# A change to a kernel

A Trainium2 kernel in Tile. Each change is traced through the code before it is run; then its result is given, and at the end why.

## The inputs

From the reference program:

~~~python
D_MODEL = 1024
BATCH = 1
SEQ = 256
DEPTH = 1
CHUNK = 64
N_LEFT_CHUNKS = 8
BAND = (N_LEFT_CHUNKS + 1) * CHUNK
D_MIX = D_MODEL
D_ATTN = D_MIX // 2
HEAD_DIM = 64
N_HEADS = D_ATTN // HEAD_DIM
D_POOL = D_MIX - D_ATTN
POOL_WINDOWS = (2, 4, 8, 16)
N_POOL_GROUPS = len(POOL_WINDOWS)
POOL_GROUP_DIM = D_POOL // N_POOL_GROUPS
REL_CLIP = 128
N_REL = 2 * REL_CLIP + 1
D_FF = 2816
D_IN = 3 * D_ATTN + D_POOL
EPS = 1e-6
NEG_INF = -1e30
DEPTH_2 = 2
N_MIXERS = 4
BLOCK_Q = 128
LN_EPS = 1e-5
RMS_EPS = 1e-6
DN_ALPHA = (2 * DEPTH_2) ** 0.25
DN_BETA = (8 * DEPTH_2) ** -0.25
ROPE_THETA = 500000.0
ROPE_FRACTION = 4
FOX_HEADS = 8
FOX_HEAD_DIM = D_MODEL // FOX_HEADS
DSA_HEADS = 8
DSA_HEAD_DIM = D_MODEL // DSA_HEADS
DSA_ROPE_DIM = DSA_HEAD_DIM // ROPE_FRACTION
DSA_NOPE_DIM = DSA_HEAD_DIM - DSA_ROPE_DIM
DSA_KV_RANK = 128
IDX_HEADS = 8
IDX_DIM = 64
IDX_ROPE_DIM = IDX_DIM // ROPE_FRACTION
TOPK_MAX = 256
RWKV_HEAD_DIM = 64
RWKV_HEADS = D_MODEL // RWKV_HEAD_DIM
def setup_inputs(seed=0):
    out = dict(first_inputs(seed))
    for name, value in second_inputs(seed + 1).items():
        if name != "x":
            out[name + "_2"] = value
    return out
def setup_inputs(seed=0):
    import zlib
    import numpy as np
    out = dict(_drawn_inputs(seed))
    spreads = {}
    factors = {'q_norm': 5.716, 'k_norm': 6.284, 'dsa_kv_norm_g_2': 8.0}
    for name, (base, spread) in spreads.items():
        noise = np.random.default_rng([zlib.crc32(name.encode()), seed]).standard_normal(out[name].shape)
        drawn = base * np.exp(spread * noise) if base else spread * noise
        out[name] = jnp.asarray(drawn.astype(out[name].dtype))
    for name, factor in factors.items():
        out[name] = (out[name] * factor).astype(out[name].dtype)
    return out
~~~

## The kernel

This version passes the check below. Parts that the changes do not touch are left out, as marked.

~~~python
import heapq
from contextlib import ExitStack
import numpy as np
import concourse.bass as bass
import concourse.tile as tile
from concourse import mybir
from concourse._compat import with_exitstack
F32 = mybir.dt.float32
F32R = mybir.dt.float32r
BF16 = mybir.dt.bfloat16
AF = mybir.ActivationFunctionType
ALU = mybir.AluOpType
AX = mybir.AxisListType
P = 128
S = 256
D = 1024
DFF = 2816
KT = D // P
FT = DFF // P
UK = 2
EPS = 1e-6
LN_EPS = 1e-5
ALPHA = 4 ** 0.25
NEG = -1e30
MARK = -3e38
SC128 = 128 ** -0.5
N_W = 8
N_RAW = 4
N_WARM = 28
X_AT = (3, 5)
AHEAD = 8
FFN_CH = [(512 * j, min(512, DFF - 512 * j)) for j in range((DFF + 511) // 512)]
MIX_CH = [(1536, 512), (512, 512), (0, 512), (1024, 512)]
FOX_CH = [("fox", 1024, 512), ("fox", 1536, 512), ("fox_fv", 0, 344),
# ... lines 35 to 37 left out
DSA_CH = [(0, 372), (372, 372),
          (0, 512), (512, 512), (1768, 512), (2280, 512)]
def unit_list():
    u = []
    def block(m, c0, w, k0=0, k1=KT, n=None):
        n = n or (UK * (512 // w) if 512 % w == 0 else UK)
        for k in range(k0, k1, n):
            u.append((m, k, min(n, k1 - k), c0, w))
    def ffn(i):
        for c0, w in FFN_CH:
            block(f"gate{i}", c0, w, n=1 if i == 1 and c0 == 0 else None)
            block(f"up{i}", c0, w)
        for n in range(2):
            block(f"down{i}", 512 * n, 512, 0, FT)
# ... lines 52 to 62 left out
    for i, (c0, w) in enumerate(DSA_CH):
        block("dsa_idx" if i < 2 else "dsa", c0, w)
    for n in range(2):
        block("dsa_out", 512 * n, 512)
    return u
UNITS = unit_list()
_GAIN = {"ffn1": 0, "mix": 8, "ffn2": 16, "final": 24, "q": 32, "k": 33, "pool": 34}
N_GAIN = 38
DUE = {
    "ffn_T": 9.5,
    "ffn_x": 3.0,
    "mix_T": 9.32,
    "mix_pool1": 1.21,
    "mix_pool2": 1.49,
    "mix_s": (0.5, 0.55, 3.0),
    "mix_pv": 1.0,
    "mix_pv2": 4.74,
    "mix_x": 2.5,
    "fox_T": 1.57,
    "fox_cum": 4.07,
    "fox_pv2": 3.2,
    "fox_x": (5.21, 6.0),
    "out_T": 2.04,
    "dsa_idx": 3.93,
    "dsa_isc": (4.17, 0.39, 10.61),
    "dsa_qT": 6.31,
    "dsa_ql": (1.0, 2.0),
    "dsa_pv2": 1.64,
    "dsa_uv": 10.62,
    "fox_s": (2.04, 2.43, 0.8, 2.8, 6.38, 6.5),
    "fox_pv": (4.5, 5.0, 5.54, 5.0, 6.0, 8.95),
    "dsa_s": (4.23, 2.5, 0.8, 1.01, 4.5, 6.12),
    "dsa_pv": (4.0, 4.0, 5.0, 5.0, 5.01, 5.05),
}
GROUPS = [(0, 0), (0, 1), (1, 0), (1, 1), (1, 2), (1, 3)]
class Kern:
    def __init__(self, ctx, tc, A):
        self.tc, self.nc, self.A, self.ctx = tc, tc.nc, A, ctx
        pool = lambda name, **k: ctx.enter_context(tc.tile_pool(name=name, bufs=1, **k))
        self.cp = pool("const")
        self.wp = pool("w")
        self.xp = pool("x")
        self.ps = pool("ps", space=bass.MemoryType.PSUM)
        self.dp = pool("d", space=bass.MemoryType.DRAM)
        self.now = 0.0
        self.heap, self.fired, self.blocked = [], set(), {}
        self.seq = 0
        self.n_dma = self.n_split = self.used = 0
# ... lines 111 to 113 left out
        for (_, _, nk, _, w) in UNITS:
            self.off.append(off)
            off += P * nk * w
    def later(self, us, fn):
        self.seq += 1
        heapq.heappush(self.heap, (self.now + us, self.seq, fn))
    def when(self, keys, us, fn):
        keys = [k for k in keys if k not in self.fired]
        if not keys:
            self.later(us, fn)
        else:
            self.blocked.setdefault(keys[0], []).append((keys[1:], us, fn))
    def fire(self, key):
        self.fired.add(key)
        for keys, us, fn in self.blocked.pop(key, ()):
            self.when(keys, us, fn)
    def pump(self):
        while self.heap and self.heap[0][0] <= self.now:
            heapq.heappop(self.heap)[2]()
    def drain(self):
        while self.heap:
            due, _, fn = heapq.heappop(self.heap)
            self.now = max(self.now, due)
            fn()
    def mm(self, out, a, b, start, stop, passes=4):
        self.nc.tensor.matmul(out, a, b, start=start, stop=stop)
        n = 1
        for s in b.shape[1:]:
            n *= s
        self.now += max(passes * n / 2400.0, 0.053) + 0.003
    def mm3(self, out, a, b, start, stop, ai=slice(None), bi=slice(None)):
        (ah, al), (bh, bl) = a, b
        self.mm(out, al[ai], bh[bi], start, False, 1)
        self.mm(out, ah[ai], bl[bi], False, False, 1)
        self.mm(out, ah[ai], bh[bi], False, stop, 1)
    def tr(self, out, a):
        p = a.shape[0]
        self.nc.tensor.transpose(out, a, self.ident[:p, :p])
        self.now += 0.109
    def bank(self, tag, dt=F32):
        return self.ps.tile([P, 512], dt, name=tag, tag=tag, bufs={"mm": 4, "tr": 2, "sc": 2}[tag])
    def prefetch(self, splits):
        nc = self.nc
        for _ in range(splits):
            if self.n_split < min(len(UNITS), self.used + AHEAD):
# ... lines 159 to 162 left out
                hi = self.wp.tile([P, UK * 512], F32R, name="whi", tag="whi", bufs=N_W)
                lo = self.wp.tile([P, UK * 512], F32R, name="wlo", tag="wlo", bufs=N_W)
                m = nk * w
                nc.scalar.copy(hi[:, :m], raw[:, :m])
                nc.vector.tensor_sub(lo[:, :m], raw[:, :m], hi[:, :m].bitcast(F32))
                self.W[i] = (hi[:, :m].rearrange("p (k n) -> p k n", k=nk),
# ... lines 169 to 171 left out
    def load(self, upto):
        while self.n_dma <= min(upto, len(UNITS) - 1):
            i = self.n_dma
            m = UNITS[i][2] * UNITS[i][4]
            raw = self.wp.tile([P, UK * 512], F32, name="raw", tag="raw", bufs=N_RAW)
            w = self.A["w"]
            self.nc.sync.dma_start(out=raw[:, :m], in_=bass.AP(
                tensor=w.tensor, offset=w.offset + self.off[i], ap=[[m, P], [1, m]]))
            self.raw[i] = raw
            self.n_dma += 1
    def half(self, acc, lhs, i, first, last, kbase=0, cols=None):
        if i not in self.W:
            self.prefetch(i + 1 - self.n_split)
        hi, lo = self.W[i]
        _, k0, nk, _, w = UNITS[i]
        xh, xl = lhs
        for k in range(nk):
            kk = k0 - kbase + k
            c = cols or slice(0, w)
            o = acc[:, 0:c.stop - c.start]
            self.mm(o, xh[:, kk, :], hi[:, k, c], first and k == 0, False, 1)
# ... lines 193 to 195 left out
    def done(self, n):
        self.used = n
    def split_psum(self, hi, lo, src, scale=None):
        nc = self.nc
        if scale is None:
            nc.scalar.copy(hi, src)
            nc.vector.tensor_sub(lo, src, hi.bitcast(F32))
            return
        n = src.shape[1]
        xg = self.xp.tile([P, n, P], F32, name="xg", tag="xg", bufs=2)
        nc.vector.tensor_tensor(xg, src, scale[:, 0:n, None].to_broadcast([P, n, P]), op=ALU.mult)
        nc.scalar.copy(hi, xg)
        nc.vector.tensor_sub(lo, xg, hi.bitcast(F32))
    def parts(self, pool, shape, name, tags=None):
        return tuple(pool.tile(shape, F32R, name=name + c, tag=tags[i] if tags else name + c)
                     for i, c in enumerate("hl"))
    def split_scaled(self, dst, src, f):
        hi, lo = dst
        self.nc.scalar.activation(hi, src, AF.Copy, scale=f)
        self.nc.vector.scalar_tensor_tensor(lo, src, f, hi.bitcast(F32), op0=ALU.mult, op1=ALU.subtract)
    def new_xT(self, t):
        self.xT[t] = tuple(self.xp.tile([P, KT, P], F32R, name=f"x{c}{t}", tag=f"x{c}{t}")
                           for c in "hl")
    def open_xT(self, t):
        self.new_xT(t)
        self.fire((self.stage, "open", t))
    def put_T(self, dst, t, src, k0, n, scale=None):
        ps = self.bank("tr")
        for k in range(n):
            self.tr(ps[:, k * P:(k + 1) * P], src[:, k * P:(k + 1) * P])
        v = ps[:, :n * P].rearrange("p (k q) -> p k q", k=n)
        hi, lo = dst
        self.split_psum(hi[:, k0:k0 + n, :], lo[:, k0:k0 + n, :], v, scale)
    def regroup(self, dst, src):
        m = src.shape[2]
        d = self.dp.tile([4, 4, 32, 256], F32, name="d", tag="d", bufs=4)[:, :, :, 0:m]
        for a in range(4):
            self.nc.gpsimd.dma_start(out=d[a].rearrange("b i m -> i b m"), in_=src[32 * a:32 * a + 32])
        self.nc.gpsimd.dma_start(out=dst, in_=d.rearrange("a b i m -> (b i) a m"))
    def x_T(self, t, half, gain=None):
        if half == 0:
            self.new_xT(t)
        g = None if gain is None else self.gain[:, gain + 4 * half:gain + 4 * half + 4]
        self.put_T(self.xT[t], t, self.x[t][:, 512 * half:512 * half + 512], 4 * half, 4, g)
    def pow(self, out, a, e=-0.5):
        self.nc.gpsimd.tensor_tensor(out, a, self.mhalf[:, 0:1].to_broadcast(list(a.shape)), op=ALU.pow)
    def small(self, name, n=1, bufs=2):
        return self.cp.tile([P, n], F32, name=name, tag=name, bufs=bufs)
    def rstd(self, t, src=None, n=D, eps=EPS):
        nc = self.nc
        src = self.x[t] if src is None else src
        sq = self.xp.tile([P, D], BF16, name="sq", tag="sq", bufs=1)
        ss = self.small(f"ss{t}")
        nc.scalar.activation(sq[:, :n], src, AF.Square, accum_out=ss)
        ms = self.small(f"ms{t}")
        nc.vector.tensor_scalar(ms, ss, 1.0 / n, eps, op0=ALU.mult, op1=ALU.add)
        r = self.small(f"rs{t}")
        self.pow(r, ms)
        return r
    def first_x(self, k, t, gain):
        hi, lo = self.xT[t]
        g = self.gain[:, gain + k:gain + k + 1]
        src = self.xin[:, k, t * P:(t + 1) * P]
        self.nc.scalar.activation(hi[:, k, :], src, AF.Copy, scale=g)
        self.nc.vector.scalar_tensor_tensor(lo[:, k, :], src, g, hi[:, k, :].bitcast(F32), op0=ALU.mult, op1=ALU.subtract)
# ... lines 261 to 305 left out
    def ffn(self, u, gain, next_gain):
        nc, tc = self.nc, self.tc
        with tc.tile_pool(name="ffn", bufs=1, reuse_waits="tile") as pool:
            hT = [tuple(pool.tile([P, FT, P], F32R, name=f"h{c}{t}") for c in "hl") for t in range(2)]
            rs = [None, None]
            hr, qr = [None, None], [None, None]
            def put_h(j, n, hd):
                for t in range(2):
                    hi, lo = (d[:, 4 * j:4 * j + n, :].rearrange("p c (a j) -> p c a j", a=4) for d in hT[t])
                    v = hd[:, :, t * 32 * n:(t + 1) * 32 * n].rearrange("p a (c j) -> p c a j", c=n)
                    self.split_psum(hi, lo, v)
            if u == 0:
                self.xin = pool.tile([P, KT, S], F32, name="xin")
                self.start(gain)
            for j, (c0, w) in enumerate(FFN_CH):
# ... lines 321 to 325 left out
                for t, acc in gen:
# ... lines 327 to 331 left out
                    th = pool.tile([P, 512], F32, name="th", bufs=2)
                    nc.scalar.activation(th[:, :w], acc[:, :w], AF.Tanh, scale=hr[t])
                    a[t] = pool.tile([P, 512], F32, name="a", bufs=3)
# ... lines 335 to 340 left out
                hb = pool.tile([P, 4, 256], F32, name="hb", bufs=2)
                for t, acc in self.chunk(u, nu):
                    h = pool.tile([P, 512], F32, name="h", bufs=2)
# ... lines 344 to 349 left out
                hd = pool.tile([P, 4, 256], F32, name="hd", bufs=2)
# ... lines 351 to 369 left out
    def softmax_part(self, pool, s, nh, nk, l, col):
        nc = self.nc
        m = self.small("nmax", 4, bufs=4)
        nc.vector.tensor_reduce(m[:, :nh], s, AX.X, ALU.max, negate=True)
        for h in range(nh):
            nc.scalar.activation(s[:, h, :], s[:, h, :], AF.Exp, bias=m[:, h:h + 1],
                                 accum_out=l[:, col + h:col + h + 1])
    def p_T(self, pool, s, nh, nk, split=False):
        ps = self.bank("tr")
        if split:
# ... lines 380 to 384 left out
            out = tuple(pool.tile([P, n, nh * P], F32R, name="pT" + c, bufs=2) for c in "hl")
# ... lines 386 to 391 left out
        out = pool.tile([P, 512], F32, name="pT", bufs=2)
# ... lines 393 to 395 left out
    def mixer(self, u, gain, next_gain):
        self.stage = "mix"
        nc, tc, A = self.nc, self.tc, self.A
        with tc.tile_pool(name="mix", bufs=1, reuse_waits="tile") as pool:
            B = pool.tile([P, 8, S], F32, name="B")
            nc.sync.dma_start(out=B, in_=A["bias"])
            nc.gpsimd.memset(B[0:64, :, 192:256], NEG)
            ac = pool.tile([P, 4 * 272], F32, name="ac")
# ... lines 404 to 407 left out
            pw = pool.tile([P, 4, P], F32, name="pw")
            nc.sync.dma_start(out=pw, in_=A["pool_w"])
            kT, qT = (pool.tile([P, 4, P], F32, name=n) for n in ("kT", "qT"))
            kTs, qTs = self.parts(pool, [P, 4, S], "kTs"), self.parts(pool, [P, 4, P], "qTs")
            v = [pool.tile([P, 512], F32, name=f"v{t}") for t in range(2)]
            uu = [pool.tile([P, 512], F32, name=f"u{t}") for t in range(2)]
            rs = [None, None]
            def qk_norm(acc, t, whole, part, g, scale):
                sq = pool.tile([P, 8, 64], F32, name="hsq", bufs=2)
# ... lines 417 to 426 left out
                kn = pool.tile([P, 8, 64], F32, name="kn", bufs=2)
                nc.vector.tensor_tensor(kn, yv, f[:, :, None].to_broadcast([P, 8, 64]), op=ALU.mult)
                def go():
                    ps = self.bank("tr")
                    knf = kn.rearrange("p h d -> p (h d)")
                    for i in range(4):
                        self.tr(ps[:, i * P:(i + 1) * P], knf[:, i * P:(i + 1) * P])
                    gc, pv_ = self.gain[:, g:g + 1], ps.rearrange("p (i q) -> p i q", i=4)
                    if t == 0:
                        nc.scalar.activation(whole, pv_, AF.Copy, scale=gc)
                    if part is not None:
                        self.split_scaled(part, pv_, gc)
                    self.fire(("mix", "T", g, t))
                self.later(DUE["mix_T"], go)
            def scores(t, b):
# ... lines 442 to 450 left out
                for e in range(2):
                    s = pool.tile([P, nh, nk], F32, name="s", bufs=6)
# ... lines 453 to 462 left out
            def pv(t, b, e, s, nh, nk):
                pT = self.p_T(pool, s, nh, nk)
                self.later(DUE["mix_pv2"], lambda: pv2(t, b, e, pT, nh, nk))
            def pv2(t, b, e, pT, nh, nk):
                if b == e == 0:
                    aT[t] = self.bank("sc").rearrange("p (i q) -> p i q", i=4)
                for i in range(nh):
                    j = nh * b + i
                    for k in range(nk // P):
                        self.mm(aT[t][64 * e:64 * e + 64, j, :], v[k][:, 128 * j + 64 * e:128 * j + 64 * e + 64],
                                pT[:, i, k, :], k == 0, k == nk // P - 1)
                if e == 1 and nh * (b + 1) == 4:
                    self.split_psum(*oT[t, "a"], aT[t])
            dT = {}
            def pool1(t):
                ps = self.bank("tr").rearrange("p (g q) -> p g q", g=4)
                for g in range(4):
                    c = slice(g * P, (g + 1) * P)
                    self.mm(ps[:, g, :], uu[t][:, c], (A11 if t else A00)[:, g, :], True, not t)
                    if t:
                        self.mm(ps[:, g, 0:16], uu[0][:, c], A01[:, g, :], False, True)
                dT[t] = pool.tile([P, 4, P], F32, name="dT", bufs=2)
                nc.scalar.copy(dT[t], ps)
                self.later(DUE["mix_pool2"], lambda: pool2(t))
            def pool2(t):
                ps = self.bank("tr").rearrange("p (g q) -> p g q", g=4)
                for g in range(4):
                    self.mm(ps[:, g, :], pw[:, g, :], dT[t][:, g, :], True, True)
                self.split_psum(*oT[t, "p"], ps, self.gain[:, _GAIN["pool"]:_GAIN["pool"] + 4])
            oT = {(t, c): tuple(pool.tile([P, 4, P], F32R, name=f"o{c}{t}{i}") for i in range(2))
                  for t in range(2) for c in "ap"}
            for t, acc in self.chunk(u, 4, gain):
                rs[t] = self.rstd(t)
                nc.scalar.activation(uu[t], acc, AF.Copy, scale=rs[t])
                self.later(DUE["mix_pool1"], lambda t=t: pool1(t))
            u += 4
            for t, acc in self.chunk(u, 4):
                qk_norm(acc, t, kT, [d[:, :, t * P:(t + 1) * P] for d in kTs], _GAIN["k"], 1.0)
            u += 4
            for t, acc in self.chunk(u, 4):
                qk_norm(acc, t, qT, qTs if t else None, _GAIN["q"], 0.125)
            u += 4
            self.when([("mix", "T", g, t) for g in (_GAIN["k"], _GAIN["q"]) for t in range(1)], DUE["mix_s"][0],
                      lambda: scores(0, 0))
            for b in range(2):
                self.when([("mix", "T", g, t) for g in (_GAIN["k"], _GAIN["q"]) for t in range(2)],
                          DUE["mix_s"][1 + b], lambda b=b: scores(1, b))
            for t, acc in self.chunk(u, 4):
                nc.scalar.activation(v[t], acc, AF.Copy, scale=rs[t])
            self.fire(("mix", "v"))
            u += 4
            o = [[self.bank("mm") for _ in range(2)] for _ in range(2)]
            for t in range(2):
                for n in range(2):
# ... lines 517 to 523 left out
            for t in range(2):
# ... lines 525 to 530 left out
                if t == 0:
                    self.later(DUE["mix_x"], lambda: self.x_T(0, 0, next_gain))
            self.done(u + 4)
            u += 4
            self.drain()
            self.x_T(1, 0, next_gain)
        return u
    def layer_norm(self, t, o, g, b, out=None):
        nc = self.nc
        x = self.x[t]
        n = len(o)
        cuts = (512, 1024) if n == 2 else (512, 768, 1024)
        cs = [slice(a, e) for a, e in zip((0,) + cuts, cuts)]
        st = self.small(f"st{t}", 6 * n).rearrange("p (a b) -> p a b", a=n)
        for i, c in enumerate(cs):
# ... lines 546 to 549 left out
        ve = self.small(f"ve{t}")
        nc.vector.tensor_scalar(ve, mv[:, 1:2], LN_EPS, None, op0=ALU.add)
        r = self.small(f"lr{t}")
        self.pow(r, ve)
        for c in cs:
            nc.vector.scalar_tensor_tensor(x[:, c], x[:, c], mv[:, 0:1], g[:, c],
                                           op0=ALU.subtract, op1=ALU.mult)
        for i, c in enumerate(cs):
            nc.vector.scalar_tensor_tensor(x[:, c], x[:, c], r, b[:, c], op0=ALU.mult, op1=ALU.add)
            if out is not None:
                (nc.sync, nc.scalar)[i % 2].dma_start(out=out[:, c], in_=x[:, c])
    def row(self, pool, name, n=D, q=None, tag=None):
        t = pool.tile([P, n], F32, name="row_" + name, tag=tag or "row_" + name)
        a = self.A[name]
        (q or self.nc.sync).dma_start(out=t, in_=bass.AP(tensor=a.tensor, offset=a.offset, ap=[[0, P], [1, n]]))
        return t
    def silu_gate(self, pool, acc, out, hr):
        nc = self.nc
        th = pool.tile([P, 512], F32, name="th", bufs=2)
        nc.scalar.activation(th, acc, AF.Tanh, scale=0.5 if hr is None else hr)
        nc.vector.scalar_tensor_tensor(out, th, 1.0, acc, op0=ALU.add, op1=ALU.mult)
    def out_proj(self, u, after, last=False):
        for t in range(2):
            o = [self.bank("mm") for _ in range(2)]
            for n in range(2):
                if last and t == n == 1:
                    o = [o[0], o[1], self.bank("mm")]
                    for j, c in enumerate((slice(0, 256), slice(256, 512))):
                        for i in range(4):
                            self.half(o[1 + j], self.xT[t], u + 4 + i, i == 0, i == 3, cols=c)
                    continue
                for i in range(4):
                    self.half(o[n], self.xT[t], u + 4 * n + i, i == 0, i == 3)
                    if t == 1:
                        self.done(u + 4 * n + i + 1)
                    if t == 1 or i % 2:
                        self.prefetch(1)
            if t == 0:
                self.before_t1()
            after(t, o)
        return u + 8
    def fox(self, u, gain):
        self.stage = "fox"
        nc, tc, A = self.nc, self.tc, self.A
        with tc.tile_pool(name="fox", bufs=1, reuse_waits="tile") as pool:
            kT, qT = (pool.tile([P, 8, P], F32, name=n) for n in ("kT", "qT"))
            kTs, qTs = self.parts(pool, [P, 8, S], "kTs"), self.parts(pool, [P, 8, P], "qTs")
            v = [pool.tile([P, D], F32, name=f"v{t}") for t in range(2)]
            gt = [pool.tile([P, D], F32, name=f"g{t}") for t in range(2)]
            ls = [pool.tile([P, 8], F32, name=f"ls{t}") for t in range(2)]
            cq = [pool.tile([P, 8], F32, name=f"cq{t}") for t in range(2)]
            ck = pool.tile([P, 8, S], F32, name="ck")
            ck0 = pool.tile([P, 8, P], F32, name="ck0")
# ... lines 603 to 607 left out
            def qk(acc, t, whole, part, h0, scale):
                y = pool.tile([P, 512], F32, name="y", bufs=2)
                nc.scalar.activation(y, acc, AF.Copy, scale=scale)
                def go():
                    ps = self.bank("tr")
                    for i in range(4):
                        self.tr(ps[:, i * P:(i + 1) * P], y[:, i * P:(i + 1) * P])
                    pv_ = ps.rearrange("p (i q) -> p i q", i=4)
                    if t == 0:
                        nc.vector.tensor_copy(whole[:, h0:h0 + 4, :], pv_)
                    if part is not None:
                        self.split_psum(*(d[:, h0:h0 + 4, :] for d in part), pv_)
                self.later(DUE["fox_T"], go)
            def qk_chunks(js):
                nonlocal u
                for j in js:
                    for t, acc in self.chunk(u, 4, gain if j == 0 else None):
                        if j == 0:
                            rs[t] = self.rstd(t)
                            hr[t], sr[t] = self.small(f"hr{t}"), self.small(f"qr{t}")
                            nc.vector.tensor_scalar(hr[t], rs[t], 0.5, None, op0=ALU.mult)
                            nc.vector.tensor_scalar(sr[t], rs[t], SC128, None, op0=ALU.mult)
                            nc.vector.scalar_tensor_tensor(self.x[t], self.x[t], rs[t], fg,
                                                           op0=ALU.mult, op1=ALU.mult)
                        if j < 2:
                            qk(acc, t, kT, [d[:, :, t * P:(t + 1) * P] for d in kTs], 4 * j, rs[t])
                        else:
                            qk(acc, t, qT, qTs if t else None, 4 * j - 8, sr[t])
                    u += 4
            zf = pool.tile([P, 2, 8], F32, name="zf")
            lt = pool.tile([P, 2, 8], F32, name="lt")
            lm = pool.tile([P, 2, 8], F32, name="lm")
            def log_f():
                nc.vector.scalar_tensor_tensor(lm, zf, -1.0, zf, op0=ALU.mult, op1=ALU.max)
                nc.scalar.activation(lt, lm, AF.Exp, scale=-1.0)
                nc.scalar.activation(lt, lt, AF.Ln, bias=1.0)
                nc.vector.tensor_scalar(lm, zf, 0.0, None, op0=ALU.min)
                for t in range(2):
                    nc.vector.tensor_sub(ls[t], lm[:, t, :], lt[:, t, :])
                self.later(DUE["fox_cum"], cums)
            def cums():
                ps = self.bank("tr")
                for t in range(2):
                    if t:
                        self.mm(ps[0:8, P:S], ls[0], self.ones, True, False)
                    self.mm(ps[0:8, t * P:(t + 1) * P], ls[t], self.tri, not t, True)
                for t in range(2):
                    c = slice(S + 8 * t, S + 8 * t + 8)
# ... lines 656 to 659 left out
                cs = pool.tile([8, S], F32, name="cs")
                nc.scalar.activation(cs, ps[0:8, 0:S], AF.Copy, scale=-1.0)
                d = self.dp.tile([8, S], F32, name="ck")
# ... lines 663 to 670 left out
            def fv_chunks(js):
                nonlocal u
                for j in js:
                    for t, acc in self.chunk(u, 4):
                        if j == 0:
                            nc.vector.scalar_tensor_tensor(zf[:, t, :], acc[:, 0:8], rs[t], bf,
                                                           op0=ALU.mult, op1=ALU.add)
                        c0 = 8 if j == 0 else 0
                        nc.scalar.activation(v[t][:, 344 * j + c0 - 8:344 * (j + 1) - 8], acc[:, c0:344],
                                             AF.Copy, scale=rs[t])
                    u += 4
# ... lines 682 to 686 left out
            def scores(t, g):
                nh, nk = (4, P) if t == 0 else (2, S)
                ps = self.bank("sc").rearrange("p (h k) -> p h k", h=nh)
                s = pool.tile([P, nh, nk], F32, name="s", bufs=3)
                for i in range(nh):
                    h = g * nh + i
                    if t == 0:
                        self.mm(ps[:, i, :], qT[:, h, :], kT[:, h, :], True, True)
                    else:
                        self.mm3(ps[:, i, :], qTs, kTs, True, True, (slice(None), h), (slice(None), h))
                    nc.vector.scalar_tensor_tensor(s[:, i, :], ps[:, i, :], cq[t][:, h:h + 1],
                                                   (ck if t else ck0)[:, h, :], op0=ALU.add, op1=ALU.add)
                self.softmax_part(pool, s, nh, nk, l[t], g * nh)
                return s, nh, nk
            O = {}
            def pv(t, g, s, nh, nk):
                pT = self.p_T(pool, s, nh, nk)
                self.later(DUE["fox_pv2"], lambda: pv2(t, g, pT, nh, nk))
            def pv2(t, g, pT, nh, nk):
                hb = g * nh // 4
                if g * nh % 4 == 0:
                    O[t, hb] = self.bank("sc")
                ps = O[t, hb]
                for i in range(nh):
                    h = g * nh + i
                    for k in range(nk // P):
                        self.mm(ps[:, (h % 4) * P:(h % 4 + 1) * P], pT[:, i, k, :],
                                v[k][:, h * P:(h + 1) * P], k == 0, k == nk // P - 1)
                if (g + 1) * nh % 4 == 0:
                    self.when([(self.stage, "gate", t, hb)], 0.0, lambda: self.gate_out(t, hb, ps, l[t], hr[t], gt[t]))
            self.fire(("fox", "v"))
            for t, g in GROUPS:
                self.when([("fox", "cum")], 0.0, lambda t=t, g=g: self.fire(("fox", "k", t, g)))
            self.attend(u, pool, gt, hr, scores, pv)
            u += 8
            self.before_t1 = self.drain
            def after(t, o):
                self.layer_norm(t, o, lg, lb)
                if t == 0:
                    self.later(DUE["fox_x"][0], lambda: (self.x_T(0, 0), self.x_T(0, 1)))
                else:
                    self.later(DUE["fox_x"][1], lambda: (self.x_T(1, 0), self.x_T(1, 1)))
            u = self.out_proj(u, after)
        return u
    def attend(self, u, pool, gt, hr, scores, pv):
        st = {}
        name = self.stage
        def sc(i):
            st[i] = scores(*GROUPS[i])
            self.when([(name, "v")], DUE[name + "_pv"][i], lambda: pv(*GROUPS[i], *st.pop(i)))
        def start(tile):
            for i, (t, g) in enumerate(GROUPS):
                if t == tile:
                    self.when([(name, "k", t, g)], DUE[name + "_s"][i], lambda i=i: sc(i))
        for t in range(2):
            start(t)
            for j in range(2):
                acc = self.bank("mm")
                for i in range(4):
                    self.half(acc, self.xT[t], u + 4 * j + i, i == 0, i == 3)
                    if t == 1:
                        self.done(u + 4 * j + i + 1)
                    self.prefetch(1)
                self.silu_gate(pool, acc, gt[t][:, 512 * j:512 * j + 512], hr[t])
                self.fire((name, "gate", t, j))
            self.open_xT(t)
    def gate_out(self, t, hb, o, l, f, gt):
        nc = self.nc
        ri = self.small("ri", 4, bufs=4)
        nc.vector.reciprocal(ri, l[:, 4 * hb:4 * hb + 4])
        nc.vector.tensor_scalar(ri, ri, f, None, op0=ALU.mult)
        for i in range(4):
            c = slice((4 * hb + i) * P, (4 * hb + i + 1) * P)
            nc.vector.scalar_tensor_tensor(gt[:, c], o[:, i * P:(i + 1) * P], ri[:, i:i + 1], gt[:, c],
                                           op0=ALU.mult, op1=ALU.mult)
        self.when([(self.stage, "open", t)], DUE["out_T"], lambda: self.put_T(
            self.xT[t], t, gt[:, 512 * hb:512 * hb + 512], 4 * hb, 4))
    def dsa(self, u, x_gain=None):
        self.stage = "dsa"
        nc, tc, A = self.nc, self.tc, self.A
        with tc.tile_pool(name="dsa", bufs=1, reuse_waits="tile") as pool:
            kvg = self.row(pool, "kv_norm", P)
            wuk = pool.tile([P, 8, P], F32, name="wuk")
            nc.sync.dma_start(out=wuk, in_=A["w_uk"])
            wuv = pool.tile([P, 8, P], F32, name="wuv")
            nc.sync.dma_start(out=wuv, in_=A["w_uv"])
            rope = pool.tile([P, 2, 96], F32, name="rope")
            nc.sync.dma_start(out=rope, in_=A["rope"])
            y = [pool.tile([P, 744], F32, name=f"y{t}", tag=f"A{t}") for t in range(2)]
            gt = [pool.tile([P, D], F32, name=f"g{t}") for t in range(2)]
            kiT, ckvT = (pool.tile([P, P], F32, name=n) for n in ("kiT", "ckvT"))
            qiT = pool.tile([P, 4, P], F32, name="qiT")
            kiTs, ckvTs = (self.parts(pool, [P, S], n) for n in ("kiTs", "ckvTs"))
            qiTs = self.parts(pool, [P, 4, P], "qiTs")
            krT = pool.tile([32, S], F32, name="krT")
            ks = pool.tile([96, S], F32R, name="ks")
            qs = pool.tile([96, 8, S], F32R, name="qs")
            ckvs = [tuple(pool.tile([P, P], F32R, name=f"ckv{c}{t}") for c in "hl") for t in range(2)]
            ckv = [pool.tile([P, P], F32, name=f"ckv{t}") for t in range(2)]
            qT = [pool.tile([P, 4, S], F32, name=f"qT{j}") for j in range(2)]
            qlT = pool.tile([P, 8, P], F32, name="qlT")
            qlTs = self.parts(pool, [P, 8, P], "qlTs", ("A0", "A1"))
            sel = [pool.tile([P, (t + 1) * P], F32, name=f"sel{t}") for t in range(2)]
            wis = [pool.tile([P, 8], F32, name=f"wis{t}") for t in range(2)]
            l = [self.small(f"ml{t}", 8) for t in range(2)]
            def do_rope(x, n, half, t, off):
                x1, x2 = x[:, :, 0:half], x[:, :, half:2 * half]
                bc = lambda o: rope[:, t, None, off + o:off + o + half].to_broadcast([P, n, half])
                m = pool.tile([P, 2, 9 * 8], F32, name="rm", bufs=2)
                m1 = m[:, 0, :n * half].rearrange("p (n d) -> p n d", n=n)
                m2 = m[:, 1, :n * half].rearrange("p (n d) -> p n d", n=n)
                nc.vector.tensor_tensor(m1, x2, bc(half), op=ALU.mult)
                nc.vector.tensor_tensor(m2, x1, bc(half), op=ALU.mult)
                nc.vector.tensor_tensor(x1, x1, bc(0), op=ALU.mult)
                nc.vector.tensor_tensor(x2, x2, bc(0), op=ALU.mult)
                nc.vector.tensor_tensor(x1, x1, m1, op=ALU.subtract)
                nc.vector.tensor_tensor(x2, x2, m2, op=ALU.add)
            def idx(t):
                do_rope(y[t][:, 0:576].rearrange("p (h d) -> p h d", h=9), 9, 8, t, 32)
                do_rope(y[t][:, 584:616].rearrange("p (h d) -> p h d", h=1), 1, 16, t, 0)
                nc.vector.tensor_scalar(wis[t], y[t][:, 576:584], 8 ** -0.5, 0.125,
                                        op0=ALU.mult, op1=ALU.mult)
                kid = pool.tile([P, 2, 64], F32, name="kid", bufs=2)
                nc.gpsimd.tensor_copy(kid, y[t][:, None, 0:64].to_broadcast([P, 2, 64]))
                r = self.rstd(t, y[t][:, 616:744], P)
                nc.vector.scalar_tensor_tensor(ckv[t], y[t][:, 616:744], r, kvg, op0=ALU.mult, op1=ALU.mult)
                self.split_psum(*ckvs[t], ckv[t])
                self.later(DUE["dsa_idx"], lambda: idx_T(t, kid))
            def idx_T(t, kid):
                c = slice(t * P, (t + 1) * P)
                ps = self.bank("tr")
                for i in range(4):
                    self.tr(ps[:, i * P:(i + 1) * P], y[t][:, 64 + i * P:64 + (i + 1) * P])
                pv_ = ps.rearrange("p (i q) -> p i q", i=4)
                if t == 0:
                    nc.scalar.copy(qiT, pv_)
                else:
                    self.split_psum(*qiTs, pv_)
                ps = self.bank("tr")
                self.tr(ps[:, 0:P], kid.rearrange("p a d -> p (a d)"))
                self.tr(ps[:, P:2 * P], ckv[t])
                self.tr(ps[0:32, 2 * P:3 * P], y[t][:, 584:616])
                if t == 0:
                    nc.vector.tensor_copy(kiT, ps[:, 0:P])
# ... lines 831 to 838 left out
                for b in range(4 // nh):
                    self.later(DUE["dsa_isc"][t + b], lambda b=b: index(t, b, nh, nk))
            def index(t, b, nh, nk):
                ps = [self.bank("sc").rearrange("p (h k) -> p h k", h=nh) for _ in range(2)]
                for i in range(nh):
                    for e in range(2):
                        j, rr = nh * b + i, slice(64 * e, 64 * e + 64)
                        if t == 0:
                            self.mm(ps[e][:, i, :], qiT[rr, j, :], kiT[rr, :], True, True)
                        else:
                            self.mm3(ps[e][:, i, :], qiTs, kiTs, True, True, (rr, j), (rr,))
                for e in range(2):
                    add(t, [2 * (nh * b + i) + e for i in range(nh)], ps[e], nh, nk)
            def add(t, hs, ps, nh, nk):
                r = pool.tile([P, nh, nk], F32, name="r", tag="ol", bufs=2)
                nc.scalar.activation(r, ps, AF.Relu)
                acc = sel[t]
                for i, h in enumerate(hs):
                    nc.vector.scalar_tensor_tensor(acc, r[:, i, :], wis[t][:, h:h + 1],
                                                   self.cmask[:, S - nk:S] if h == 0 else acc,
                                                   op0=ALU.mult, op1=ALU.add)
                if hs[-1] == 7:
                    if t == 1:
                        self.fire(("dsa", "idx"))
                    for _ in range(8):
                        m8 = self.small("m8", 8)
                        nc.vector.max(m8, acc)
                        nc.vector.match_replace(acc, m8, acc, MARK)
                    nc.vector.tensor_scalar(acc, acc, -2e38, NEG, op0=ALU.is_gt, op1=ALU.mult)
                    nc.vector.tensor_add(acc, acc, self.cmask[:, S - nk:S])
                    self.fire(("dsa", "sel", t))
            for t in range(2):
                if t == 1:
                    self.drain()
                accs = [self.bank("mm"), self.bank("mm")]
                for b in range(2):
                    for i in range(4):
                        self.half(accs[b], self.xT[t], u + 4 * b + i, i == 0, i == 3)
                        if t == 1:
                            self.done(u + 4 * b + i + 1)
                            self.prefetch(1)
                    nc.scalar.copy(y[t][:, 372 * b:372 * b + 372], accs[b][:, 0:372])
                if t == 0:
                    self.later(0.0, lambda: idx(0))
                else:
                    idx(1)
            u += 8
            def q_evac(acc, t, j):
                yq = pool.tile([P, 512], F32, name="yq", bufs=2)
                nc.scalar.copy(yq, acc)
                do_rope(yq.rearrange("p (h d) -> p h d", h=4), 4, 16, t, 0)
                def go():
                    ps = self.bank("tr")
                    for i in range(4):
                        self.tr(ps[:, i * P:(i + 1) * P], yq[:, i * P:(i + 1) * P])
                    hs, c = slice(4 * j, 4 * j + 4), slice(t * P, (t + 1) * P)
                    nc.scalar.activation(qT[j][:, :, c], ps.rearrange("p (i q) -> p i q", i=4), AF.Copy,
                                         scale=SC128)
                    nc.scalar.copy(qs[0:32, hs, c], qT[j][0:32, :, c])
                    nc.vector.tensor_sub(qs[32:64, hs, c], qT[j][0:32, :, c], qs[0:32, hs, c].bitcast(F32))
                    nc.scalar.copy(qs[64:96, hs, c], qs[0:32, hs, c].bitcast(F32))
                    if t == 1:
                        for g in range(2):
                            self.later(DUE["dsa_ql"][g], lambda g=g: q_lat(2 * j + g))
                self.later(DUE["dsa_qT"], go)
            def q_lat(g):
                ps = self.bank("sc").rearrange("p (h k) -> p h k", h=2)
                for i in range(2):
                    self.mm(ps[:, i, :], wuk[:, 2 * g + i, :], qT[g // 2][:, 2 * (g % 2) + i, :], True, True)
                nc.scalar.copy(qlT[:, 2 * g:2 * g + 2, :], ps[:, :, 0:P])
                self.split_psum(*(d[:, 2 * g:2 * g + 2, :] for d in qlTs), ps[:, :, P:S])
                self.fire(("dsa", "ql", g))
            for j in range(2):
                for t, acc in self.chunk(u, 4):
                    q_evac(acc, t, j)
                u += 4
            def scores(t, g):
                nh, nk = (4, P) if t == 0 else (2, S)
                ps = self.bank("sc").rearrange("p (h k) -> p h k", h=nh)
                c = slice(t * P, (t + 1) * P)
                for i in range(nh):
                    h = g * nh + i
                    if t == 0:
                        self.mm(ps[:, i, :], qlT[:, h, :], ckvT, True, False)
                    else:
                        self.mm3(ps[:, i, :], qlTs, ckvTs, True, False, (slice(None), h))
                    self.mm(ps[:, i, :], qs[:, h, c], ks[:, 0:nk], False, True, 1)
                s = pool.tile([P, nh, nk], F32, name="s", bufs=3)
                nc.vector.tensor_tensor(s, ps, sel[t][:, None, :].to_broadcast([P, nh, nk]), op=ALU.add)
                self.softmax_part(pool, s, nh, nk, l[t], g * nh)
                return s, nh, nk
            OL = {}
            def pv(t, g, s, nh, nk):
                pT = self.p_T(pool, s, nh, nk, True)
                self.later(DUE["dsa_pv2"], lambda: pv2(t, g, pT, nh, nk))
            def pv2(t, g, pT, nh, nk):
                hb = g * nh // 4
                if g * nh % 4 == 0:
                    OL[t, hb] = self.bank("sc")
                ps = OL[t, hb]
                h = g * nh % 4
                for k in range(nk // P):
                    self.mm3(ps[:, h * P:(h + nh) * P], ckvs[k], [p[:, k, :] for p in pT],
                             k == 0, k == nk // P - 1)
                if (g + 1) * nh % 4 == 0:
                    ol = pool.tile([P, 512], F32, name="ol", bufs=2)
                    nc.scalar.copy(ol, ps)
                    self.later(DUE["dsa_uv"], lambda: uv(t, hb, ol))
            def uv(t, hb, ol):
                ps = self.bank("sc")
                for i in range(4):
                    self.mm(ps[:, i * P:(i + 1) * P], ol[:, i * P:(i + 1) * P], wuv[:, 4 * hb + i, :], True, True)
                self.when([(self.stage, "gate", t, hb)], 0.0, lambda: self.gate_out(t, hb, ps, l[t], 0.5, gt[t]))
            self.fire(("dsa", "v"))
            for t, g in GROUPS:
                ql = [("dsa", "ql", i) for i in ((2 * g, 2 * g + 1) if t == 0 else (g,))]
                self.when([("dsa", "sel", t)] + ql, 0.0, lambda t=t, g=g: self.fire(("dsa", "k", t, g)))
            self.attend(u, pool, gt, [None, None], scores, pv)
            u += 8
            rows = []
            def before_t1():
                self.drain()
                rows.extend((self.row(pool, "ln_g1", tag="A0"), self.row(pool, "ln_b1", tag="A1")))
            self.before_t1 = before_t1
            def after(t, o):
                self.layer_norm(t, o, *rows, A["out"][t * P:(t + 1) * P, :])
            u = self.out_proj(u, after, True)
        return u
    def start(self, gain):
        nc, A = self.nc, self.A
        nc.scalar.dma_start(out=self.gain, in_=A["gain"])
        for k in range(4):
            nc.sync.dma_start(out=self.xin[:, k, :], in_=A["xT"][:, k, :])
            self.load(k)
        for k in (4, 6):
            nc.sync.dma_start(out=self.xin[:, k:k + 2, :], in_=A["xT"][:, k:k + 2, :])
        warm = self.small("warm")
        nc.scalar.activation(warm, self.mhalf, AF.Tanh)
        ps = self.bank("tr")
        for _ in range(N_WARM):
            nc.tensor.matmul(ps[:, 0:P], self.zero, self.zero, start=True, stop=True)
# ... lines 980 to 987 left out
    def run(self):
        nc, tc, A = self.nc, self.tc, self.A
        self.x = [self.xp.tile([P, D], F32, name=f"x{t}") for t in range(2)]
        self.xT = [None, None]
        self.cst = cst = self.cp.tile([P, 3 * P + S], F32, name="cst")
        self.gain = self.cp.tile([P, N_GAIN], F32, name="gain")
        self.mhalf = self.cp.tile([P, 1], F32, name="mhalf")
        nc.vector.memset(self.mhalf, -0.5)
        self.zero = self.cp.tile([P, P], BF16, name="zero")
# ... lines 997 to 1002 left out
        u = self.fox(u, _GAIN["final"])
        u = self.dsa(u)
        assert u == len(UNITS)
@with_exitstack
def tile_kernel(ctx, tc, A):
    Kern(ctx, tc, A).run()
def shape_constants():
# ... lines 1010 to 1016 left out
    avg = np.zeros((P, 4 * 272), f)
    tt = np.arange(S)
    for g, w in enumerate((2, 4, 8, 16)):
        m = ((tt[:, None] <= tt[None, :]) & (tt[:, None] > tt[None, :] - w))
        m = m / np.minimum(w, tt + 1)[None, :] - np.eye(S)
        avg[:, g * P:(g + 1) * P] = m[:P, :P]
        avg[:, 512 + g * P:512 + (g + 1) * P] = m[P:, P:]
# ... lines 1024 to 1026 left out
    for rot in (32, 16):
        inv = (f(1.0) / (f(500000.0) ** (np.arange(0, rot, 2, dtype=f) / f(rot)))).astype(f)
        ang = tt.astype(f)[:, None] * inv[None, :]
        h = rot // 2
        for n, a in ((0, np.cos(ang)), (1, np.sin(ang))):
            rope[:, :, o + n * h:o + (n + 1) * h] = a.astype(f).reshape(2, P, h).transpose(1, 0, 2)
        o += rot
    return {"cst": cst, "avg": avg, "rope": rope}
def layout(inp):
    a = {k: np.asarray(v) for k, v in inp.items()}
    fox, dsa = a["fox_w_in_2"], a["dsa_w_in_2"]
    q, ckv, kr, qi, ki, wi = (dsa[:, s:e] for s, e in (
        (0, 1024), (1024, 1152), (1152, 1184), (1184, 1696), (1696, 1760), (1760, 1768)))
# ... lines 1040 to 1053 left out
    gain = np.concatenate([col(a[n][0]) for n in ("ffn1_norm", "mix_norm", "ffn2_norm", "final_norm")]
                          + [col(np.tile(a[n][0], 2)) for n in ("q_norm", "k_norm")]
# ... lines 1056 to 1069 left out
def kernel(**inputs):
    import concourse.bacc as bacc
    from concourse.bass_utils import run_bass_kernel_spmd
    arrays = layout(inputs)
    nc = bacc.Bacc("TRN2", target_bir_lowering=False, num_devices=1)
    A = {k: nc.dram_tensor("in_" + k, v.shape, mybir.dt.from_np(v.dtype), kind="ExternalInput").ap()
         for k, v in arrays.items()}
    A["out"] = nc.dram_tensor("out_0", (S, D), F32, kind="ExternalOutput").ap()
    with tile.TileContext(nc) as tc:
        tile_kernel(tc, A)
    r = run_bass_kernel_spmd(nc, [{"in_" + k: v for k, v in arrays.items()}], core_ids=[0])
    return r.results[0]["out_0"].reshape(1, S, D)
~~~

## The check

Each version is built for the chip and then run in the instruction-level simulator with its race detector on. The run must end, and the outputs must be finite and agree with the reference within bounds. A version can fail by a data race, a semaphore race, a deadlock, NaN or inf, wrong values, a read of memory that it has not written, or a refusal by the build. The simulator fills memory that was never written with NaN and refuses most reads of bytes that still belong to an earlier tile. Tile gives a tile its slot at its first write; tiles of one tag take their slots in the order in which the code first writes them, while other ready work may be reordered; a deadlock over slots is found when the kernel is built.

## Change 1, to the kernel above

~~~diff
--- before.py
+++ after.py
@@ -85,7 +85,7 @@
     "out_T": 2.04,
     "dsa_idx": 3.93,
     "dsa_isc": (4.17, 0.39, 10.61),
-    "dsa_qT": 6.31,
+    "dsa_qT": 9.0,
     "dsa_ql": (1.0, 2.0),
     "dsa_pv2": 1.64,
     "dsa_uv": 10.62,
@@ -565,7 +565,7 @@
         return t
     def silu_gate(self, pool, acc, out, hr):
         nc = self.nc
-        th = pool.tile([P, 512], F32, name="th", bufs=2)
+        th = pool.tile([P, 512], F32, name="th", tag="yq" if self.stage == "dsa" else "th", bufs=2)
         nc.scalar.activation(th, acc, AF.Tanh, scale=0.5 if hr is None else hr)
         nc.vector.scalar_tensor_tensor(out, th, 1.0, acc, op0=ALU.add, op1=ALU.mult)
     def out_proj(self, u, after, last=False):
@@ -773,7 +773,7 @@
             rope = pool.tile([P, 2, 96], F32, name="rope")
             nc.sync.dma_start(out=rope, in_=A["rope"])
             y = [pool.tile([P, 744], F32, name=f"y{t}", tag=f"A{t}") for t in range(2)]
-            gt = [pool.tile([P, D], F32, name=f"g{t}") for t in range(2)]
+            gt = [pool.tile([P, D], F32, name=f"g{t}") for t in range(1)]
             kiT, ckvT = (pool.tile([P, P], F32, name=n) for n in ("kiT", "ckvT"))
             qiT = pool.tile([P, 4, P], F32, name="qiT")
             kiTs, ckvTs = (self.parts(pool, [P, S], n) for n in ("kiTs", "ckvTs"))
@@ -887,19 +887,25 @@
                 yq = pool.tile([P, 512], F32, name="yq", bufs=2)
                 nc.scalar.copy(yq, acc)
                 do_rope(yq.rearrange("p (h d) -> p h d", h=4), 4, 16, t, 0)
+                if t == 0:
+                    self.qb = pool.tile([P, 4, 256], F32, name="qb", tag="g1")
+                nc.vector.transpose(self.qb[:, :, t * P:(t + 1) * P].rearrange("p b (c j) -> p b c j", c=4),
+                                    yq.rearrange("p (c b j) -> p b c j", c=4, b=4))
+                if t == 0:
+                    return
+                qd = pool.tile([P, 4, 256], F32, name="qd")
+                self.regroup(qd, self.qb)
                 def go():
-                    ps = self.bank("tr")
-                    for i in range(4):
-                        self.tr(ps[:, i * P:(i + 1) * P], yq[:, i * P:(i + 1) * P])
-                    hs, c = slice(4 * j, 4 * j + 4), slice(t * P, (t + 1) * P)
-                    nc.scalar.activation(qT[j][:, :, c], ps.rearrange("p (i q) -> p i q", i=4), AF.Copy,
-                                         scale=SC128)
-                    nc.scalar.copy(qs[0:32, hs, c], qT[j][0:32, :, c])
-                    nc.vector.tensor_sub(qs[32:64, hs, c], qT[j][0:32, :, c], qs[0:32, hs, c].bitcast(F32))
-                    nc.scalar.copy(qs[64:96, hs, c], qs[0:32, hs, c].bitcast(F32))
-                    if t == 1:
-                        for g in range(2):
-                            self.later(DUE["dsa_ql"][g], lambda g=g: q_lat(2 * j + g))
+                    hs = slice(4 * j, 4 * j + 4)
+                    for tt in range(2):
+                        c = slice(tt * P, (tt + 1) * P)
+                        nc.scalar.activation(qT[j][:, :, c].rearrange("p c (a j) -> p c a j", a=4),
+                                             qd[:, :, c].rearrange("p a (c j) -> p c a j", c=4), AF.Copy, scale=SC128)
+                        nc.scalar.copy(qs[0:32, hs, c], qT[j][0:32, :, c])
+                        nc.vector.tensor_sub(qs[32:64, hs, c], qT[j][0:32, :, c], qs[0:32, hs, c].bitcast(F32))
+                        nc.scalar.copy(qs[64:96, hs, c], qs[0:32, hs, c].bitcast(F32))
+                    for g in range(2):
+                        self.later(DUE["dsa_ql"][g], lambda g=g: q_lat(2 * j + g))
                 self.later(DUE["dsa_qT"], go)
             def q_lat(g):
                 ps = self.bank("sc").rearrange("p (h k) -> p h k", h=2)
@@ -953,6 +959,7 @@
             for t, g in GROUPS:
                 ql = [("dsa", "ql", i) for i in ((2 * g, 2 * g + 1) if t == 0 else (g,))]
                 self.when([("dsa", "sel", t)] + ql, 0.0, lambda t=t, g=g: self.fire(("dsa", "k", t, g)))
+            gt.append(pool.tile([P, D], F32, name="g1", tag="g1"))
             self.attend(u, pool, gt, [None, None], scores, pv)
             u += 8
             rows = []
~~~

### Trace

1. The diff, hunk by hunk.
- `DUE["dsa_qT"]` goes from 6.31 to 9.0, so each `go` of the q projection is emitted later.
- `silu_gate`: `th` takes tag `yq` in stage dsa, 2 slots of 2048 bytes.
- `gt` in dsa holds only `g0` at first.
- `q_evac`: a DVE transpose of `yq` into `self.qb` (tag `g1`, [P,4,256]), then `regroup` into `qd` through DRAM tag `d`. `go` fills `qT[j]` and `qs` from `qd`, with no `tr` bank.
- Before `attend`, `g1` is appended to `gt`, tag `g1`.

2. Does the later `dsa_qT` upset slot order? One half is 2 k-slices of 3 matmuls: 6 × (512/2400 + 0.003) = 1.298 us. A q chunk is 8 halves, 10.38 us. `go` for j=0 is due 9.0 after its `q_evac`, and the seventh half ends at 9.09. So it would be emitted before `regroup` writes the second `qd`, if the left-out lines of `half` or `chunk` pump there. Even if it came later, its only inputs are `qd` of j=0, so it is ready work that could free the slot. The single `qd` slot forms no cycle.

3. Do the attention tiles still fit their slots? The third mm of a half, the pump placement and `p_T` are partly left out, so times are estimates. Take 0 as the `q_evac` of j=1, t=1. `go` is due at 9.0, `q_lat(2)` and `q_lat(3)` about 10 and 11 plus 0.86 each, so `("dsa","k",0,1)` fires near 12 to 13 and `scores(0,1)` comes near 15. `start(1)` runs near 13.6 to 14.5, so scores (1,0), (1,1) and (1,2) are due 0.8, 1.01 and 4.5 later. `pv(0,1)` follows its scores by 4.0. Hence a fourth `s` may be requested with `bufs=3` full. Is that a cycle? `p_T` of (0,1) needs its own `s`, a `tr` bank and a `pT` slot. None of these is held by the waiting `s(1,2)`. As ready work it can be scheduled first and frees the slot. No cycle there.

4. Is there one through `sc` (2) and `ol` (2)? `ol(0,0)` and `ol(1,0)` are held until their `uv`. `OL[0,1]` can be copied out only after one `uv` frees an `ol`. If `OL[1,1]` took the second `sc` before `uv(0,0)` was written, `uv(0,0)` would have no bank and all would wait. So compare the two.
- Slow case, with `q_lat(1)` after time 0: `scores(0,0)` ends near 8.4, `pv` is due at 12.4, `pv2` at 14.8 and it ends near 16.45, so `uv(0,0)` is due at 27.07. `scores(1,2)` ends near 20.2, `pv` is due at 25.2 and `pv2(1,2)` near 27.7.
- Likelier case, with `index(1,1)` (12 matmuls, 1.3 us) and `q_lat(0)` lengthening the j=1 chunk: both `ql` keys of (0,0) have fired by 0, so `("dsa","k",0,0)` fires at the first pump in `attend`, near 1.3, `scores(0,0)` ends near 7.6 and `uv(0,0)` is due near 26.2, against about 26.8.

In both, `uv(0,0)` comes first, by 0.6 us or more. Its `gate` key fired long before, in the first half of `attend`, so its bank is freed at once. `uv(0,1)` then needs only one bank beside `OL[1,1]`. The margin is thin, and this remains a residual risk.

5. Does `th` on tag `yq` block? The four `yq` tiles now end with the DVE transpose in `q_evac`, and `go` no longer reads them. `th` is first written in `attend`, after all four, with the same [P,512] F32 shape. `self.stage` is "dsa" throughout. Closed.

6. Is `g1` safe? Order of first writes: `qb` j=0 (t=0), `qb` j=1 (t=0), then `gt[1]` in the t=1 pass of `attend`. Each `qb` ends with the four DMA reads of `regroup`, emitted in the t=1 call. `qb` j=1 waits for those reads and nothing holds them. `gt[1]` is read as `gt[t]` only after the append; the lambda in `uv` indexes the list itself when it runs, so it has two entries by then. The `t == 0` branch creates `qb`, so t must come first. `chunk` is partly left out, but `qT` of t=0 alone feeds early work in the mixer, which fits that order.

7. Is the layout right? `yq` column is 128c + 32b + j, with c the head and b the dim block. The skill page on VectorE says the transpose works in 32×32 blocks. So `qb[32a+j, b, 128t+32c+i]` is token 32a+i, head c, dim 32b+j. Examples: token 0, head 3, dim 127 sits at `qb[31, 3, 96]`; token 127 of t=1, head 0, dim 0 at `qb[96, 0, 159]`. `regroup` stores `d[a,b,i,m] = src[32a+i,b,m]` and loads partition 32b+i at [a,m]. The first value lands at `qd[127, 0, 96]`, the second at `qd[0, 3, 159]`. `go` reads "p a (c j) -> p c a j": for tt=0, c=3, a=0, j=0 gives `qT[j][127, 3, 0]`. For tt=1 the second gives `qT[j][0, 0, 255]`. Both are right, and a middle value (a=2, b=1, c=2) maps likewise to partition 32+j, token 64+i.

8. Are all bytes written? Both t calls fill the halves 0:128 and 128:256 of `qb` for all b. m is 256, so `d` is filled by a=0..3 and `qd` entirely. `do_rope` precedes the transpose. Closed.

9. Are operands legal and ordered? The transpose is SBUF to SBUF F32, 128 partitions, both views [P,4,4,32]. DMA partitions come from dim 0: the source slices 32 partitions, `qd` takes (b i) as 128, and all regrouping stands on the DRAM side, as the Trainium skill's "DMA: Bandwidth & Descriptors" asks. The load reads DRAM that four stores wrote; that page says a queue does not order them, but `d` is a Tile tile, so its accesses are tracked. `go` writes 32-partition ranges of `qs` as before.

10. Space: `g1` stays 4096 bytes, `th` frees 4096, `qd` adds 4096. Net zero.

11. No certain fault appears. The riskiest new access is the `gt[1]` write into the `g1` slot after the `qb` DMAs, closed by the four reads in `regroup` being emitted before `attend`. What remains is the thin `uv(0,0)` margin of step 4. The forecast is a pass.

Verdict before the run: it passes the check (chance of passing: 77 in 100).

### Result

The version read memory that it had not written, or went out of bounds.

~~~text
RuntimeError: Attempt to read data for sbuf tensor xh0_6052 (id: 1123) accessed memory that's potentially conflicting with
  - xh0_5229 (line 217, id: 964)
~~~

## Trying a fix

The message sets a read of `xh0_6052` (id 1123) against bytes still owned by `xh0_5229` (id 964, line 217). Both are `xT[0]` high parts from `new_xT`; the newer likely comes from `open_xT(0)` in dsa, as the change alters no earlier emission. `out_proj` reads slices 0 to 3 at i=0,1 and 4 to 7 at i=2,3, but no key orders it after `put_T`; its drain comes only after t=0. `dsa_qT` 9.0 puts the j=1 `go` 2.69 later, and `("dsa","k",0,1)` waits for its `q_lat` pair. With scores near 15, 4.0, 1.64, 10.62 and 2.04 put `put_T(0,1)` beyond 33, likely after `attend` ends. A repair must emit each half before its read. Restoring 6.31 would only bring back an unguarded margin; the shared `out_proj` also covers fox.

~~~diff
--- before.py
+++ after.py
@@ -131,6 +131,6 @@
         while self.heap and self.heap[0][0] <= self.now:
             heapq.heappop(self.heap)[2]()
-    def drain(self):
-        while self.heap:
+    def drain(self, key=None):
+        while self.heap and key not in self.fired:
             due, _, fn = heapq.heappop(self.heap)
             self.now = max(self.now, due)
@@ -580,4 +580,5 @@
                     continue
                 for i in range(4):
+                    self.drain((self.stage, "put", t, i // 2))
                     self.half(o[n], self.xT[t], u + 4 * n + i, i == 0, i == 3)
                     if t == 1:
@@ -760,6 +761,8 @@
             nc.vector.scalar_tensor_tensor(gt[:, c], o[:, i * P:(i + 1) * P], ri[:, i:i + 1], gt[:, c],
                                            op0=ALU.mult, op1=ALU.mult)
-        self.when([(self.stage, "open", t)], DUE["out_T"], lambda: self.put_T(
-            self.xT[t], t, gt[:, 512 * hb:512 * hb + 512], 4 * hb, 4))
+        def put():
+            self.put_T(self.xT[t], t, gt[:, 512 * hb:512 * hb + 512], 4 * hb, 4)
+            self.fire((self.stage, "put", t, hb))
+        self.when([(self.stage, "open", t)], DUE["out_T"], put)
     def dsa(self, u, x_gain=None):
         self.stage = "dsa"
~~~

Each half of `out_proj` outside the `last and t == n == 1` branch now pops deferred work in due order until the `put_T` that fills its four slices has been emitted, so Tile sees the write before the read; that branch follows the n=0 halves of t=1, which have already required both. Calls of `drain` without a key still empty the heap. No tile, slot or byte is added. The risk is that popping early shifts `OL[1,1]` against the `uv` calls on `sc` and `ol`, but due order keeps them much as built. Wrong values hidden so far are the other risk. Chance of passing: 85 in 100.

The patched version passed the check.

The pass confirms that emitting each `put_T` half before its read cures the fault, with `dsa_qT` at 9.0 and every tag kept; the patched version was not run on a chip. Given up is some spreading of deferred work between the halves of `out_proj`. The t=0 pass of `dsa` still reads fox's `x_T(0, ...)` behind `DUE["fox_x"][0]` alone, without a key; that place deserves the same guard.

## Why change 1 failed

A read emitted before its write cannot get that write's data. This rule comes from the code and the message. Before the change only the modelled times protected these lines: `put_T` happened to come due before the t=0 pass of `out_proj` needed it. A chip would be harmed too, as the matmul would use old activations.

The trace in hindsight. Step 2 asked too narrow a question, "Does the later `dsa_qT` upset slot order?", and tested `qd` alone; what it says of `qd` stands. Steps 3 and 4 followed the delay through `s`, `sc` and `ol`, but stopped at the banks of the two `uv` calls. No step visited the reader in `out_proj`.

Step 4 put `uv(0,0)` at 26.2 to 27.07. Adding its four matmuls (0.86) and 2.04 gives about 29 to 30, and `uv(0,1)` is due only later. Comparing those with the end of `attend`, whose 16 halves take 20.8 us plus the work popped between them, would have exposed the missing guard. It would not have shown exactly when each item is emitted, as the lines that call `pump` are left out.

Step 11's "What remains is the thin `uv(0,0)` margin" is therefore false. That slot-cycle risk did not fail the build here, since the simulator reached the read. The patched version keeps the same delays and tags and also built.

To carry over. When a change lengthens a delay, or takes modelled work from in front of a reader, in a kernel whose emission order comes from a modelled clock, follow the delayed chain to its last write, here `put_T`. Check that a key or drain puts it before the first reader of those bytes. Where only the timing numbers do, compare the two times.
